# A change to a kernel

A Trainium2 kernel in Tile for eight cores. Each change is traced through the code before it is run; then its result is given, and at the end why.

## The inputs

From the reference program:

~~~python
D_MODEL = 1024
BATCH = 1
SEQ = 512
DEPTH = 1
ATTN_GROUPS = ((128, 1), (512, 4), (2048, 16))
N_ATTN_GROUPS = len(ATTN_GROUPS)
HEADS_PER_GROUP = 6
ATTN_HEADS = N_ATTN_GROUPS * HEADS_PER_GROUP
HEAD_DIM = 64
ATTN_WIDTH = ATTN_HEADS * HEAD_DIM
ATTN_OUT_WIDTH = HEADS_PER_GROUP * HEAD_DIM
REL_BUCKETS = 32
REL_MAX_DISTANCE = 2048
POOL_WINDOWS = (2, 4, 8, 16)
POOL_WIDTH = D_MODEL
POOL_GROUP = POOL_WIDTH // len(POOL_WINDOWS)
SSD_INNER = D_MODEL
SSD_HEAD_DIM = 64
SSD_HEADS = SSD_INNER // SSD_HEAD_DIM
SSD_GROUPS = 2
SSD_STATE = 128
SSD_CONV = 4
SSD_CHUNK = 128
SSD_XBC = SSD_INNER + 2 * SSD_GROUPS * SSD_STATE
D_FF = 2816
FFN_CONV = 3
N_BRANCH = 3
NORM_EPS = 1e-6
IN_SPLIT_SIZES = (ATTN_WIDTH, ATTN_WIDTH, ATTN_WIDTH, POOL_WIDTH, SSD_INNER, SSD_XBC, SSD_HEADS, N_BRANCH * D_MODEL)
IN_WIDTH = sum(IN_SPLIT_SIZES)
kernel_name = "hybrid_gated_dilattn_pool_ssd_trunk"
~~~

The reference program's inputs, by name, type and shape, before any split over the cores:

~~~text
x: bfloat16 [1, 512, 1024]
rel_bias: bfloat16 [32, 18]
ln1_g: bfloat16 [1, 1024]
w_in: bfloat16 [1, 1024, 10128]
b_gate: bfloat16 [1, 3072]
w_a: bfloat16 [1, 384, 1024]
pool_w: bfloat16 [1, 4, 256, 256]
pool_scale: bfloat16 [1, 1024]
w_b: bfloat16 [1, 1024, 1024]
ssd_conv_w: bfloat16 [1, 4, 1536]
ssd_conv_b: bfloat16 [1, 1536]
ssd_dt_bias: bfloat16 [1, 16]
ssd_a_log: bfloat16 [1, 16]
ssd_d: bfloat16 [1, 16]
ssd_norm_w: bfloat16 [1, 1024]
w_c: bfloat16 [1, 1024, 1024]
w_o: bfloat16 [1, 1024, 1024]
ln2_g: bfloat16 [1, 1024]
ffn_w_up: bfloat16 [1, 1024, 5632]
ffn_conv_w: bfloat16 [1, 3, 5632]
ffn_conv_b: bfloat16 [1, 5632]
ffn_w_down: bfloat16 [1, 2816, 1024]
final_g: bfloat16 [1024]
~~~

## The kernel

This version passes the check below. Parts that the changes do not touch are left out, as marked.

~~~python
import math
from contextlib import ExitStack
import numpy as np
import ml_dtypes
import concourse.bass as bass
from concourse import mybir
BF = mybir.dt.bfloat16
F32 = mybir.dt.float32
ALU = mybir.AluOpType
ACT = mybir.ActivationFunctionType
AX = mybir.AxisListType
GROUPS = [list(range(8))]
EPS = 1e-6
NEG = -1.0e30
BUCKETS = 32
MAXDIST = 2048
KT = 8
TOK = 512
OWN = 64
def input_shard_spec():
    eight = ("core_a", "core_b", "hbm")
    return {
        "b_gate": (None, eight),
        "ssd_dt_bias": (None, eight),
        "ssd_a_log": (None, eight),
        "ssd_d": (None, eight),
        "ffn_w_down": (None, eight, None),
    }
def _bucket(dist):
    half = BUCKETS // 2
    nf = np.maximum(dist, 1).astype(np.float32)
    large = half + (np.log(nf / np.float32(half)) / np.float32(math.log(MAXDIST / half))
                    * np.float32(BUCKETS - half)).astype(np.int32)
    return np.where(dist < half, dist, np.minimum(large, BUCKETS - 1))
# ... lines 35 to 48 left out
def _pool_bands():
    out = np.zeros((4, 128, 272), np.float32)
    k = np.arange(128)[:, None]
    t = np.arange(128)[None, :]
    for gi, w in enumerate((2, 4, 8, 16)):
        inside = ((t - k) >= 0) & ((t - k) < w)
        out[gi, :, 0:128] = inside / np.minimum(t + 1, w) - (t == k)
        out[gi, :, 128:256] = inside / w - (t == k)
        far = t[:, :16] + 128 - k
        out[gi, :, 256:272] = ((far >= 0) & (far < w)) / w
    return out.astype(ml_dtypes.bfloat16)
def kernel(tc, ins, outs):
    nc = tc.nc
    pid = nc.partition_id()
    hh = pid // 4
    res = pid % 4
    ds = bass.ds
    def mm(out, lhsT, rhs, start=True, stop=True):
        nc.tensor.matmul(out, lhsT, rhs, start=start, stop=stop)
    onehot_d = nc.inline_tensor(_bias_onehot(), name="bias_onehot")
    side_d = nc.inline_tensor(np.repeat(np.eye(2, dtype=np.float32), 64, axis=0), name="side")
    bands_d = nc.inline_tensor(_pool_bands(), name="pool_bands")
    scr = nc.dram_tensor("bias_rows", [6 * 1536], BF)
    ET = mybir.EngineType
    with ExitStack() as outer:
        outer.enter_context(tc.manual_schedule(engines={ET.PE, ET.Activation, ET.SP}))
        sb = outer.enter_context(tc.sbuf_pool(name="sb", bufs=1))
        psp = outer.enter_context(tc.psum_pool(name="ps", bufs=8))
        ctx = ExitStack()
        cur = [sb]
        def T(shape, dt, name):
            return cur[0].tile(shape, dt, name=name)
        def PS(shape=(128, 512), dt=F32, name="ps"):
            return psp.tile(list(shape), dt, name=name, tag="ps")
        pw = T([128, 4, 2, 256], BF, "pw")
        wb = T([128, KT, 1024], BF, "wb")
        wc = T([128, KT, 1024], BF, "wc")
        wa = T([96, 4, 1024], BF, "wa")
        wo = T([128, KT, 1024], BF, "wo")
        snd_p = T([128, 8, OWN], BF, "snd_p")
        snd_s = T([128, 8, OWN], BF, "snd_s")
        snd_a = T([96, 2, 8, 16], BF, "snd_a")
        snd_g = T([128, 8, 3, OWN], BF, "snd_g")
        ident = T([128, 128], BF, "ident")
        ones = T([128, 128], BF, "ones")
        mhalf = T([128, 4], F32, "mhalf")
        epsc = T([128, 1], F32, "epsc")
        pv = T([128, 64], F32, "pv")
        frow = T([8, 352], BF, "frow")
        rp = T([128, 8, OWN], BF, "rp")
        rs = T([128, 8, OWN], BF, "rs")
        ra = T([96, 8, 2, 16], BF, "ra")
        rg = T([128, 8, 3, OWN], BF, "rg")
        warm = T([128, 4], F32, "warm")
        sq = T([128, KT, OWN], BF, "sq")
        ysw = T([128, KT, OWN], BF, "ysw")
        ysn = T([128, 2, 4, OWN], BF, "ysn")
        nrm = T([128, 2, OWN], F32, "nrm")
        qT = T([128, KT, OWN], BF, "qT")
        xoT = T([128, KT, OWN], BF, "xoT")
        t1 = T([128, KT, OWN], F32, "t1")
        t2 = T([128, KT, OWN], F32, "t2")
        blank = T([128, 512], BF, "blank")
        p1 = ctx.enter_context(tc.sbuf_pool(name="p1", bufs=1))
        cur[0] = p1
        def table(func):
            nc.scalar.activation(warm[:, 1:2], warm[:, 0:1], func)
        def exchange(dst, src, pattern):
            with tc.collective(replica_groups=GROUPS, shared_outs=[dst[:]], sems=1) as cc:
                inc = cc.remote_dma_broadcast_einops(dst[:], src[:], remote_sem=cc.sems[0], rearrange=pattern)
                cc.wait_inc(cc.sems[0], inc, acquire=[dst[:]])
        def share(dst, src, pattern):
            with tc.collective(replica_groups=GROUPS, shared_outs=[d for d in dst], sems=len(dst)) as cc:
                incs = [cc.remote_dma_broadcast_einops(d, o, remote_sem=cc.sems[n], repeat=pattern)
                        for n, (d, o) in enumerate(zip(dst, src))]
                for n, d in enumerate(dst):
                    cc.wait_inc(cc.sems[n], incs[n], acquire=[d])
        def heat(n):
            hp = PS()
            for _ in range(n):
                mm(hp[:], ones[:], blank[:])
        SYNC = mybir.DependencyInfo(mybir.DependencyClass.Sync, mybir.DependencyReason.DATA)
        paced = []
        def load(out, in_, depth=2):
            d = nc.sync.dma_start(out=out, in_=in_)
            if len(paced) >= depth:
                tc.add_manual_dep(d.ins, paced[-depth].ins.name, SYNC, reason="paced loads")
            paced.append(d)
            return d
        xin = T([128, 4, 1024], BF, "xin")
        rows1 = T([8, 128], BF, "rows1")
        tab = T([33, 18], BF, "tab")
        nc.scalar.dma_start(out=rows1[:], in_=ins["ln1_g"][0].rearrange("(k p) -> k p", p=128))
        for t in range(4):
            nc.sync.dma_start(out=xin[:, t, :], in_=ins["x"][0, t * 128:(t + 1) * 128, :])
        W = ins["w_in"][0].rearrange("(k p) c -> p k c", p=128)
# ... lines 145 to 152 left out
        Pall = xin[:].rearrange("p a b -> p (a b)")[:, 0:2304].rearrange("p (a b c) -> p a b c", a=3, b=6)
        nc.sync.dma_start(out=tab[0:32, :], in_=ins["rel_bias"][:, :])
        load(wpd[:, :, 0:128], W[:, :, ds(pid * 128 + 3456, 128)], 9)
        load(wpd[:, :, 128:130], W[:, :, ds(pid * 2 + 7040, 2)], 9)
        nc.sync.dma_start(out=onehot[:], in_=onehot_d[ds(res, 1), :, :].rearrange("o p c -> (o p) c"))
        load(wtri[:], W[:, :, ds(pid * 384, 384)], 9)
        load(wssd[:, :, 128:256], W[:, :, ds((pid // 2) * 128 + 6528, 128)])
        load(wssd[:, :, 0:128], W[:, :, ds(pid * 128 + 5504, 128)])
        load(wssd[:, :, 256:384], W[:, :, ds(pid * 128 + 4480, 128)])
        load(wv2[:], W[:, :, ds(hh * 192 + 2304 + 768, 256)])
        load(wgt[:], W[:, :, ds(pid * 384 + 7056, 384)])
        load(pw[:], ins["pool_w"][0].rearrange("g (k p) d -> p g k d", p=128))
        anti8 = T([128, 128], BF, "anti8")
        tri = T([128, 128], BF, "tri")
        tgt = T([128, 128], BF, "tgt")
        negm = T([128, 4, 128], BF, "negm")
        nc.vector.memset(warm[:], 1.0)
        nc.vector.memset(epsc[:], EPS)
        nc.vector.memset(ident[:], 0.0)
        nc.vector.memset(blank[:], 0.0)
        nc.vector.memset(ones[:], 1.0)
        nc.vector.memset(anti8[:], 0.0)
        nc.vector.memset(tri[:], 1.0)
        nc.vector.memset(tgt[:], 1.0)
        nc.vector.memset(negm[:], 0.0)
        nc.vector.memset(mhalf[:], -0.5)
        nc.vector.memset(tab[32:33, :], NEG)
        table(ACT.Sqrt)
        nc.gpsimd.affine_select(out=ident[:], in_=ident[:], compare_op=ALU.not_equal, fill=1.0, base=0,
                                pattern=[[-1, 128]], channel_multiplier=1)
        rows = T([16, 128], BF, "rows")
        rows2 = T([35, 128], BF, "rows2")
        head2 = T([128, 3, 2], BF, "head2")
        bands = T([128, 272], BF, "bands")
        nc.gpsimd.dma_start(out=rows[0:4, :], in_=ins["ssd_conv_w"][0][:, ds(pid * 128, 128)])
        nc.gpsimd.dma_start(out=rows[4:8, :], in_=ins["ssd_conv_w"][0][:, ds((pid // 2) * 128 + 1024, 128)])
        nc.gpsimd.dma_start(out=rows[8:9, :], in_=ins["ssd_conv_b"][:, ds(pid * 128, 128)])
        nc.gpsimd.dma_start(out=rows[9:10, :], in_=ins["ssd_conv_b"][:, ds((pid // 2) * 128 + 1024, 128)])
        nc.gpsimd.dma_start(out=head2[:, 0, :], in_=ins["ssd_dt_bias"][0].partition_broadcast(128))
        nc.gpsimd.dma_start(out=bands[:], in_=bands_d[ds(pid // 2, 1), :, :].rearrange("o p c -> (o p) c"))
        nc.gpsimd.affine_select(out=tgt[:], in_=tgt[:], compare_op=ALU.is_gt, fill=0.0, base=0,
                                pattern=[[-1, 128]], channel_multiplier=1)
        nc.gpsimd.affine_select(out=tri[:], in_=tri[:], compare_op=ALU.is_ge, fill=0.0, base=0,
                                pattern=[[1, 128]], channel_multiplier=-1)
        nc.gpsimd.affine_select(out=negm[:], in_=negm[:], compare_op=ALU.is_ge, fill=NEG, base=0,
                                pattern=[[0, 4], [1, 128]], channel_multiplier=-1)
        nc.gpsimd.affine_select(out=anti8[:], in_=anti8[:], compare_op=ALU.not_equal, fill=8.0, base=-127,
                                pattern=[[1, 128]], channel_multiplier=1)
        nc.gpsimd.dma_start(out=head2[:, 1, :], in_=ins["ssd_a_log"][0].partition_broadcast(128))
        for h in range(2):
            nc.gpsimd.dma_start(out=head2[64 * h:64 * h + 64, 2, 0:1], in_=ins["ssd_d"][0, h:h + 1].partition_broadcast(64))
        side = T([128, 1], F32, "side")
        nc.gpsimd.dma_start(out=side[:], in_=side_d[:, ds(hh, 1)])
        nc.gpsimd.dma_start(out=rows2[32:35, :], in_=ins["b_gate"][0].rearrange("(k p) -> k p", p=128))
        M = T([128, 2, 512], BF, "M")
        sgs_all = T([128, 2, 512], F32, "sgs_all")
        ss = T([128, 4], F32, "ss")
        rstd = T([128, 4], F32, "rstd")
        uTp = T([128, KT, TOK + 3], BF, "uTp")
        nc.vector.memset(uTp[:, :, 0:3], 0.0)
        uT = uTp[:, :, 3:TOK + 3]
        g1_ps = PS([128, 1024], BF)
        nc.tensor.transpose(g1_ps[:, 0:8], rows1[:], ident[0:8, 0:8])
        G1 = T([128, 8], F32, "G1")
        nc.vector.tensor_copy(G1[:], g1_ps[:, 0:8])
        dgs = [T([128, 128], BF, f"dg{t}") for t in range(4)]
        with tc.manual_schedule(engines={ET.DVE}):
            def square(t):
                if t % 2 == 0:
                    nc.vector.scalar_tensor_tensor(sgs_all[:].rearrange("p a b -> p (a b)"), xin[:, t, :], 1.0, xin[:, t, :],
                                                   op0=ALU.mult, op1=ALU.mult, accum_out=ss[:, t:t + 1])
                else:
                    nc.scalar.activation(M[:].rearrange("p a b -> p (a b)"), xin[:, t, :], ACT.Square, accum_out=ss[:, t:t + 1])
            def root(t):
                nc.scalar.activation(rstd[:, t:t + 1], ss[:, t:t + 1], ACT.Sqrt, bias=epsc[:], scale=1.0 / 1024)
                nc.vector.reciprocal(rstd[:, t:t + 1], rstd[:, t:t + 1])
                nc.vector.tensor_scalar(dgs[t][:], ident[:], rstd[:, t:t + 1], None, op0=ALU.mult)
            def flip(t):
                for half in range(2):
                    up = PS(name="ups")
                    for k in range(4):
                        kk = half * 4 + k
                        mm(up[:, k * 128:(k + 1) * 128], xin[:, t, kk * 128:(kk + 1) * 128], dgs[t][:])
                    dst = uT[:, half * 4:half * 4 + 4, t * 128:(t + 1) * 128]
                    if half == 0 or t == 3:
                        nc.vector.tensor_tensor(dst, up[:].rearrange("p (k j) -> p k j", k=4),
# ... lines 239 to 267 left out
        pv_ps = PS([128, 1024], BF)
        nc.tensor.transpose(pv_ps[:, 0:10], rows[0:10, :], ident[0:10, 0:10])
        nc.vector.tensor_copy(pv[:, 0:10], pv_ps[:, 0:10])
        cdiag = T([128, 8, 128], BF, "cdiag")
        for c in range(3):
            bp = PS()
            if c < 2:
                mm(bp[0:6, :], tab[:, 0:6], onehot[:, c * 512:c * 512 + 512])
            else:
                for g in (1, 2):
                    mm(bp[0:6, (g - 1) * 256:g * 256], tab[:, 6 * g:6 * g + 6], onehot[:, (3 + g) * 256:(4 + g) * 256])
            put = nc.scalar.copy if c == 0 else nc.vector.tensor_copy
            put(frows[:, :, 2 * c:2 * c + 2].rearrange("p m b -> p b m"), bp[0:6, :].rearrange("p (b m) -> p b m", b=2))
        nc.gpsimd.dma_start(out=scr[:].rearrange("(a b) -> a b", b=1536), in_=frows.rearrange("p m b -> p (m b)"))
        for n, name in enumerate(("pool_scale", "ssd_norm_w", "ln2_g", "final_g")):
            src = ins[name] if name == "final_g" else ins[name][0]
            nc.gpsimd.dma_start(out=rows2[n * 8:n * 8 + 8, :], in_=src.rearrange("(k p) -> k p", p=128))
        for s in range(2):
            nc.gpsimd.dma_start(out=frow[s * 4:s * 4 + 3, :], in_=ins["ffn_conv_w"][0][:, ds(pid * 352 + s * 2816, 352)])
            nc.gpsimd.dma_start(out=frow[s * 4 + 3:s * 4 + 4, :], in_=ins["ffn_conv_b"][:, ds(pid * 352 + s * 2816, 352)])
        snd_q = T([128, 2, 4, 2, 128], BF, "snd_q")
        rq = T([128, 8, 2, 128], BF, "rq")
        bca = T([128, 8, 256], BF, "bca")
        kall = T([128, 8, 256], BF, "kall")
        vall = T([128, 8, 192], BF, "vall")
        ebs, Ls = [], []
        nc.scalar.copy(uTr[:].unsqueeze(3), uv[:, :, :, ds(res, 1)])
        outer.enter_context(tc.manual_schedule(engines={ET.Pool}))
        hand = ctx.enter_context(tc.manual_schedule(engines={ET.DVE}))
        legs = outer.enter_context(ExitStack())
        cc = legs.enter_context(tc.collective(replica_groups=GROUPS, sems=8, shared_outs=[
            t[:] for t in (rq, bca, kall, vall, rp, rs, rg, ra)]))
        sent = {}
        def send(n, dst, src, **pattern):
            sent[n] = (cc.remote_dma_broadcast_einops(dst, src, remote_sem=cc.sems[n], **pattern), dst)
        def take(n):
            cc.wait_inc(cc.sems[n], sent[n][0], acquire=[sent[n][1]])
        def tri_proj(b, dsts):
            qp = PS()
            for k in range(KT):
                mm(qp[:], wtri[:, k, b * 128:(b + 1) * 128], uT[:, k, :], start=k == 0, stop=k == KT - 1)
            for n, (h, at) in enumerate(dsts):
                put = nc.scalar.copy if (b + n) % 2 else nc.vector.tensor_copy
                done = put(snd_q[:, h, :, at, :], qp[:].rearrange("p (j r) -> p r j", r=4))
            return done
        tri_proj(0, ((0, 0),))
        d32 = T([128, 1], F32, "d32")
# ... lines 315 to 318 left out
        abf = T([128, 4, 2], BF, "abf")
        nc.vector.tensor_tensor(abf[:], dt[:], A2[:].unsqueeze(1).to_broadcast([128, 4, 2]), op=ALU.mult)
        aflat = abf[:].rearrange("p c h -> p (c h)")
        for i in range(4, 8):
            nc.vector.tensor_scalar(cdiag[:, i, :], ident[:], pv[:, i:i + 1], None, op0=ALU.mult)
        tri_proj(1, ((0, 1), (1, 1)))
        tp = PS()
        mm(tp[:, 0:8], tgt[:], aflat)
        mm(tp[:, 8:16], ones[:], aflat)
        mm(tp[:, 16:24], tri[:], aflat)
        dec = T([128, 2, 4, 2], F32, "dec")
        nc.scalar.activation(dec[:].rearrange("p a c h -> p (a c h)"), tp[:, 0:16], ACT.Exp)
        acs = T([128, 4, 2], F32, "acs")
        nc.vector.tensor_copy(acs[:].rearrange("p c h -> p (c h)"), tp[:, 16:24])
        for i in range(4):
            nc.vector.tensor_scalar(cdiag[:, i, :], ident[:], pv[:, i:i + 1], None, op0=ALU.mult)
        paced.append(tri_proj(2, ((1, 0),)))
        send(0, rq[:], snd_q[:].rearrange("p h r b j -> p (h r) b j"), rearrange="R p S b j -> S p R b j")
        bias = T([128, 3, 128, 6], BF, "bias")
        v = scr[:][ds(hh * 6144 + 6, 16)]
        load(bias[:, 0:2], bass.AP(v.tensor, v.offset, [[6, 128], [1536, 2], [1, 768]]), 1)
        v = scr[:][ds(hh * 1536 + 3072 + 6, 16)]
        load(bias[:, 2], bass.AP(v.tensor, v.offset, [[6, 128], [1, 768]]), 2)
        bcs_ps, sgs_ps = [], []
        for h in range(2):
            bc = PS()
            for c in range(4):
                mm(bc[:, c * 128:(c + 1) * 128], abf[:, c, h:h + 1].to_broadcast([128, 128]), tri[:])
            sg = PS()
            mm(sg[:], ident[:], negm[:].rearrange("p c l -> p (c l)"), start=True, stop=False)
            for c in range(4):
                mm(sg[:, c * 128:(c + 1) * 128], abf[:, c, h:h + 1].to_broadcast([128, 128]), tri[:], start=False, stop=c == 3)
            bcs_ps.append(bc)
            sgs_ps.append(sg)
        for h in range(2):
            nc.vector.tensor_tensor(sgs_all[:, h, :].rearrange("p (c l) -> p c l", c=4), sgs_ps[h][:].rearrange("p (c l) -> p c l", c=4),
                                    acs[:, :, h].unsqueeze(2).to_broadcast([128, 4, 128]), op=ALU.subtract)
            eb = T([128, 512], BF, f"eb{h}")
            nc.scalar.activation(eb[:], bcs_ps[h][:], ACT.Exp)
            L = T([128, 512], BF, f"L{h}")
# ... lines 359 to 365 left out
        BC = T([128, 2, 512], BF, "BC")
# ... lines 367 to 397 left out
        nc.vector.tensor_copy(V2[:, 0:128], vp[:, ds(hh * 64, 128)])
        nc.vector.tensor_copy(V2[:, 128:192], vp[:, ds(hh * -128 + 128, 64)])
        cp = PS()
        for j in range(4):
            mm(cp[:], cdiag[:, j, :], pre[:, j:j + 512], start=j == 0, stop=j == 3)
        nc.scalar.activation(xs[:], cp[:], ACT.Silu, bias=pv[:, 8:9])
        vtp = PS([128, 1024], BF)
        for n in range(4):
            nc.tensor.transpose(vtp[:, n * 128:(n + 1) * 128], rq[:, 6 + n // 2, n % 2, :], ident[:])
        vtv = vtp[:, 0:512].rearrange("p (v b j) -> p v b j", v=2, b=2)
        nc.vector.tensor_copy(vt[:, :, 0:128], vtv[:, :, 0, :])
        last_vt = nc.vector.tensor_copy(vt[:, :, 128:192], vtv[:, :, 1, ds(hh * 64, 64)])
        send(3, vall[:], vt[:, 0, :], repeat="R p f -> S p R f")
        qm = T([128, 3, 128], BF, "qm")
        nc.vector.tensor_scalar(qm[:], rq[:, 0:3, 1, :], side[:], None, op0=ALU.mult)
        zp = PS()
        for k in range(KT):
            mm(zp[:], wssd[:, k, 256:384], uT[:, k, :], start=k == 0, stop=k == KT - 1)
        nc.scalar.activation(zs[:], zp[:], ACT.Silu)
        pv2_ps = PS([128, 1024], BF)
        nc.tensor.transpose(pv2_ps[:, 0:35], rows2[:], ident[0:35, 0:35])
        nc.vector.tensor_copy(pv[:, 15:50], pv2_ps[:, 0:35])
        PSC, NW, G2, GF, BG = (pv[:, 15:23], pv[:, 23:31], pv[:, 31:39], pv[:, 39:47], pv[:, 47:50])
        bgh = T([128, 3], F32, "bgh")
        nc.vector.tensor_scalar(bgh[:], BG, 0.5, None, op0=ALU.mult)
        xop = PS()
        for k in range(KT):
            mm(xop[:, k * 64:(k + 1) * 64], xin[:, ds(pid // 2, 1), k * 128:(k + 1) * 128].rearrange("p o c -> p (o c)"),
               ident[:, ds((pid % 2) * 64, 64)])
        nc.scalar.copy(xoT[:].rearrange("p k j -> p (k j)"), xop[:])
        paced.append(last_vt)
        for dst, name in ((wb, "w_b"), (wc, "w_c")):
            src = ins[name][0].rearrange("(k p) d -> p k d", p=128)
            for k in range(0, KT, 2):
                load(dst[:, k:k + 2, :], src[:, k:k + 2, :], 1 if name == "w_b" and k == 0 else 2)
        A = ins["w_a"][0]
        load(wa[:, 0:2, :], A[0:192, :].rearrange("(q p) d -> p q d", p=96))
        load(wa[:, 2, :], A[256:352, :])
        load(wa[0:32, 3, :], A[352:384, :], 3)
        load(wa[32:96, 3, :], A[192:256, :], 4)
        src = ins["w_o"][0].rearrange("(k p) d -> p k d", p=128)
        for k in range(0, KT, 2):
            load(wo[:, k:k + 2, :], src[:, k:k + 2, :], 4 if k == 0 else 2)
        take(1)
        nc.vector.tensor_copy(BC[:].rearrange("p b (r j) -> p b r j", r=2),
                              bca[:].rearrange("p (b q) j -> p b q j", b=2)[:, :, ds(hh * 2, 2), :])
        xT, BT, CT = xs[:], BC[:, 0, :], BC[:, 1, :]
        xtp = PS([128, 1024], BF)
        for c in range(4):
            nc.tensor.transpose(xtp[:, c * 128:(c + 1) * 128], xT[:, c * 128:(c + 1) * 128], ident[:])
        xc = T([128, 4, 2, 64], BF, "xc")
        nc.vector.tensor_tensor(xc[:], xtp[:, 0:512].rearrange("p (c h q) -> p c h q", c=4, h=2),
                                dt[:].unsqueeze(3).to_broadcast([128, 4, 2, 64]), op=ALU.mult)
        btp = PS([128, 1024], BF)
        for c in range(3):
            nc.tensor.transpose(btp[:, c * 128:(c + 1) * 128], BT[:, c * 128:(c + 1) * 128], ident[:])
        cbp = PS()
        for c in range(4):
            s = slice(c * 128, (c + 1) * 128)
            mm(cbp[:, s], BT[:, s], CT[:, s])
        k0s = T([128, 4, 256], BF, "k0s")
        v0s = T([128, 4, 192], BF, "v0s")
        take(2)
        xcd = T([128, 3, 2, 64], BF, "xcd")
        nc.vector.tensor_tensor(xcd[:], xc[:, 0:3], dec[:, 0, 0:3, :].unsqueeze(3).to_broadcast([128, 3, 2, 64]), op=ALU.mult)
        Btok = T([128, 3, 128], BF, "Btok")
        nc.scalar.copy(Btok[:].rearrange("p c n -> p (c n)"), btp[:, 0:384])
        CE = T([128, 2, 512], BF, "CE")
# ... lines 466 to 469 left out
        table(ACT.Exp)
        def gate_proj(i):
            gp = PS()
            for k in range(KT):
                mm(gp[:], wgt[:, k, i * 128:(i + 1) * 128], uT[:, k, :], start=k == 0, stop=k == KT - 1)
            th = T([128, 512], BF, f"th{i}")
            nc.scalar.activation(th[:], gp[:], ACT.Tanh, bias=bgh[:, i:i + 1], scale=0.5)
            return th
        def gate_half(i, th):
            return nc.vector.tensor_scalar(snd_g[:, :, i, :], th[:].rearrange("p (s j) -> p s j", s=8), 0.5, 0.5,
                                           op0=ALU.mult, op1=ALU.add)
# ... lines 481 to 483 left out
        th = gate_proj(0)
# ... lines 485 to 497 left out
        def qblk(g, i):
            return rq[64 * i:64 * i + 64, g, 0, :] if i < 2 else qm[:, g, :]
        def kblk(g, i):
            return rq[64 * i:64 * i + 64, 3 + g, 0, :] if i < 2 else rq[:, 3 + g, 1, :]
        rl = T([128, 3], F32, "rl")
        l2 = T([128, 3, 2], F32, "l2")
        def scores(i):
# ... lines 505 to 517 left out
            P = Pall[:, i]
# ... lines 519 to 522 left out
        def p_transpose(i):
            ptp = PS([128, 1024], BF)
            for b in range(6):
                nc.tensor.transpose(ptp[:, b * 128:(b + 1) * 128], Pall[:, i, b, :], ident[:])
            PT = PTall[:, i]
            nc.vector.tensor_copy(PT.rearrange("p a b -> p (a b)"), ptp[:, 0:768])
            return PT
        def pv_mm(i, PT):
            for b in range(6):
                if b < 4:
                    rhs = v0s[:, b, 64 * i:64 * i + 64]
                else:
                    rhs = vt[:, 1, 64 * i:64 * i + 64] if b == 4 else V2[:, 64 * i:64 * i + 64]
                mm(ops[:, i * 64:(i + 1) * 64], PT[:, b, :], rhs, start=b == 0, stop=b == 5)
        scores(0)
        scores(1)
        scores(2)
        gate_half(0, th)
        yp = PS()
        for h in range(2):
            for c in range(4):
                s = slice(c * 128, (c + 1) * 128)
                o = yp[64 * h:64 * h + 64, s]
                mm(o, xc[:, c, h, :], M[:, h, s], start=True, stop=c == 0)
                if c:
                    mm(o, prev[:, c - 1, h, :], CE[:, h, s], start=False, stop=True)
        yf = T([128, 512], F32, "yf")
        nc.vector.scalar_tensor_tensor(yf[:], xT, d32[:], yp[:], op0=ALU.mult, op1=ALU.add)
        nc.vector.tensor_tensor(snd_s[:].rearrange("p a b -> p (a b)"), yf[:], zs[:], op=ALU.mult)
        send(5, rs[:], snd_s[:], rearrange="R p S j -> S p R j")
        th = gate_proj(1)
        PT0 = p_transpose(0)
        PT1 = p_transpose(1)
        PT2 = p_transpose(2)
        gate_half(1, th)
        qp = PS()
        for g in range(4):
            for m in range(2):
                for k in range(2):
                    o = (g * 2 + m) * 64
                    mm(qp[:, o:o + 64], pw[:, g, k, m * 128:(m + 1) * 128], rp[:, g * 2 + k, :], start=k == 0, stop=k == 1)
        ops = PS()
        pv_mm(0, PT0)
        pv_mm(1, PT1)
        nc.vector.tensor_tensor(rl[:], l2[:, :, 0], l2[:, :, 1], op=ALU.add)
        nc.vector.reciprocal(rl[:], rl[:])
        pv_mm(2, PT2)
        On = T([128, 3, 64], BF, "On")
        nc.vector.tensor_tensor(On[:], ops[:, 0:192].rearrange("p (i q) -> p i q", i=3),
                                rl[:].unsqueeze(2).to_broadcast([128, 3, 64]), op=ALU.mult)
        gp = PS()
        for k in range(3):
            mm(gp[:], wgt[:, k, 256:384], uT[:, k, :], start=k == 0, stop=False)
        otp = PS([128, 1024], BF)
        onf = On[:].rearrange("p i q -> p (i q)")
        for a in range(2):
            nc.tensor.transpose(otp[0:96, a * 128:(a + 1) * 128], onf[:, a * 96:(a + 1) * 96], ident[:])
        for k in range(3, KT):
            mm(gp[:], wgt[:, k, 256:384], uT[:, k, :], start=False, stop=k == KT - 1)
        th = T([128, 512], BF, "th2")
        nc.scalar.activation(th[:], gp[:], ACT.Tanh, bias=bgh[:, 2:3], scale=0.5)
        done_a = nc.vector.tensor_copy(snd_a[:].rearrange("p a s j -> p (a s j)"), otp[0:96, 0:256])
        send(7, ra[:], snd_a[:], rearrange="R p a S j -> S p R a j")
        gate_half(2, th)
        send(6, rg[:], snd_g[:], rearrange="R p S i j -> S p R i j")
        take(5)
        take(6)
        take(7)
        nc.scalar.activation(sq[:], rs[:], ACT.Square)
        table(ACT.Sqrt)
        def bc8(v):
            return v.unsqueeze(2).to_broadcast([128, KT, OWN])
        def p8(ps):
            return ps[:].rearrange("p (k j) -> p k j", k=KT)
        nc.vector.tensor_tensor(qT[:], p8(qp), bc8(PSC), op=ALU.mult)
        nps = PS()
        for g in range(2):
            for k in range(4):
                mm(nps[:, g * 64:(g + 1) * 64], ones[:], sq[:, g * 4 + k, :], start=k == 0, stop=k == 3)
        nc.scalar.activation(nrm[:].rearrange("p g j -> p (g j)"), nps[:, 0:128], ACT.Sqrt, bias=epsc[:], scale=1.0 / 512)
        nc.vector.tensor_tensor(ysw[:], rs[:], bc8(NW), op=ALU.mult)
        nc.vector.reciprocal(nrm[:], nrm[:])
        nc.vector.tensor_tensor(ysn[:], ysw[:].rearrange("p (g k) j -> p g k j", g=2),
                                nrm[:].unsqueeze(2).to_broadcast([128, 2, 4, OWN]), op=ALU.mult)
        ybp = PS()
        for m in range(8):
            for k in range(KT):
                mm(ybp[:, m * 64:(m + 1) * 64], wb[:, k, m * 128:(m + 1) * 128], qT[:, k, :], start=k == 0, stop=k == KT - 1)
        gate = rg[:].rearrange("p r i j -> p (r i) j")
        nc.vector.tensor_tensor(t1[:], p8(ybp), gate[:, 8:16, :], op=ALU.mult)
        ycp = PS()
        for m in range(8):
            for k in range(KT):
                mm(ycp[:, m * 64:(m + 1) * 64], wc[:, k, m * 128:(m + 1) * 128], ysn[:, k // 4, k % 4, :],
                   start=k == 0, stop=k == KT - 1)
        nc.vector.tensor_tensor(t2[:], p8(ycp), gate[:, 16:24, :], op=ALU.mult)
        nc.vector.tensor_tensor(t1[:], t1[:], t2[:], op=ALU.add)
        legs.close()
        ctx.close()
        cur[0] = outer.enter_context(tc.sbuf_pool(name="p2", bufs=1, reuse_waits="tile"))
        y = T([128, 8, 512], BF, "y")
        za = T([128, 8, 512], BF, "za")
        wup = T([128, KT, 704], BF, "wup")
        wdn = T([128, 3, 1024], BF, "wdn")
        wu = ins["ffn_w_up"][0].rearrange("(k p) c -> p k c", p=128)
        paced.append(done_a)
        load(wup[:, :, 0:352], wu[:, :, ds(pid * 352, 352)], 1)
        def p4(ps):
            return ps[:, 0:256].rearrange("p (k j) -> p k j", k=4)
        HALF = (slice(0, 4), slice(4, 8))
        wop = [PS() for q in range(4)]
        QRT = [slice(2 * q, 2 * q + 2) for q in range(4)]
        def p2(ps):
            return ps[:, 0:128].rearrange("p (k j) -> p k j", k=2)
        for q in range(4):
            mm(wop[q][:, 0:128], ident[:], xoT[:, QRT[q]].rearrange("p k j -> p (k j)"), start=True, stop=False)
        t0 = T([128, KT, OWN], F32, "t0")
        mg = T([128, KT, OWN], BF, "mg")
        for a in range(2):
            yap = PS()
            for m in range(4):
                for q in range(4):
                    mm(yap[:, m * 64:(m + 1) * 64], wa[:, q, (4 * a + m) * 128:(4 * a + m + 1) * 128],
                       ra[:, (q // 2) * 4:(q // 2) * 4 + 4, q % 2, :].rearrange("p r j -> p j r"), start=q == 0, stop=q == 3)
            nc.vector.tensor_tensor(t0[:, HALF[a]], p4(yap), gate[:, HALF[a], :], op=ALU.mult)
            nc.vector.tensor_tensor(mg[:, HALF[a]], t0[:, HALF[a]], t1[:, HALF[a]], op=ALU.add)
        x1 = T([128, KT, OWN], F32, "x1")
        sq1 = T([128, KT, OWN], BF, "sq1")
        x1g = T([128, KT, OWN], BF, "x1g")
        xga = [T([128, 8, 2, OWN], BF, f"xga{q}") for q in range(4)]
        nr1 = T([128, OWN], F32, "nr1")
        rbc = T([128, 8, OWN], F32, "rbc")
        for kh in range(2):
            for q in range(4):
                for m in range(2):
                    for k in range(4 * kh, 4 * kh + 4):
                        mm(wop[q][:, m * 64:(m + 1) * 64], wo[:, k, (2 * q + m) * 128:(2 * q + m + 1) * 128], mg[:, k, :],
                           start=False, stop=k == KT - 1 and m == 1)
        n1p = PS()
        with tc.collective(replica_groups=GROUPS, shared_outs=[t[:] for t in xga] + [rbc[:]], sems=5) as cc:
            incs = []
            for q in range(4):
                nc.vector.tensor_tensor(x1g[:, QRT[q]], p2(wop[q]), G2[:, QRT[q]].unsqueeze(2).to_broadcast([128, 2, OWN]), op=ALU.mult)
                nc.scalar.activation(sq1[:, QRT[q]], p2(wop[q]), ACT.Square)
                incs.append(cc.remote_dma_broadcast_einops(xga[q][:], x1g[:, QRT[q]], remote_sem=cc.sems[q], repeat="R p k j -> S p R k j"))
                for k in (2 * q, 2 * q + 1):
                    mm(n1p[:, 0:64], ones[:], sq1[:, k, :], start=k == 0, stop=k == KT - 1)
            nc.scalar.activation(nr1[:], n1p[:, 0:64], ACT.Sqrt, bias=epsc[:], scale=1.0 / 1024)
            table(ACT.Silu)
            last_u2 = nc.vector.reciprocal(nr1[:], nr1[:])
            incs.append(cc.remote_dma_broadcast_einops(rbc[:], nr1[:], remote_sem=cc.sems[4], repeat="R p j -> S p R j"))
            for q in range(4):
                cc.wait_inc(cc.sems[q], incs[q], acquire=[xga[q][:]])
            cc.wait_inc(cc.sems[4], incs[4], acquire=[rbc[:]])
        for q in range(4):
            put = nc.scalar.copy(x1[:, QRT[q]], p2(wop[q]))
# ... lines 679 to 684 left out
        WID = (128, 128, 96)
# ... lines 686 to 694 left out
        def up_mm(i, s, q):
            wd = WID[i]
            if q == 0:
                ups[i, s] = PS()
            for k in range(2):
                kk = 2 * q + k
                mm(ups[i, s][0:wd, :], wup[:, kk, s * 352 + i * 128:s * 352 + i * 128 + wd], xga[q][:, :, k, :],
                   start=kk == 0, stop=kk == KT - 1)
# ... lines 703 to 708 left out
        def scale_up(i, s):
            wd = WID[i]
            H = Hs[i, s]
            nc.vector.tensor_tensor(H[0:wd, 2:514], ups[i, s][0:wd, :], rb[0:wd], op=ALU.mult)
            nc.scalar.activation(cs[1, i, s][0:wd], H[0:wd, 1:513], ACT.Copy, scale=w(i, s, 1))
            nc.gpsimd.tensor_scalar(cs[2, i, s][0:wd], H[0:wd, 2:514], w(i, s, 2), w(i, s, 3), op0=ALU.mult, op1=ALU.add)
        def tap0(i, s, act=False):
            wd = WID[i]
            if act:
                nc.scalar.activation(cs[0, i, s][0:wd], Hs[i, s][0:wd, 0:512], ACT.Copy, scale=w(i, s, 0))
            else:
                nc.vector.tensor_scalar(cs[0, i, s][0:wd], Hs[i, s][0:wd, 0:512], w(i, s, 0), None, op0=ALU.mult)
        def add(i, s, j):
            a, b = cs[j, i, s][0:WID[i]], cs[j + 1, i, s][0:WID[i]]
            nc.vector.tensor_tensor(b, a, b, op=ALU.add)
        def silu(i):
            nc.scalar.activation(sls[i][0:WID[i]], cs[2, i, 0][0:WID[i]], ACT.Silu)
        def glu(i):
            wd = WID[i]
            nc.vector.tensor_tensor(hT[0:wd, i, :], sls[i][0:wd], cs[2, i, 1][0:wd], op=ALU.mult)
# ... lines 729 to 772 left out
        def down(m, i):
            wd = WID[i]
            mm(dps[m][:], wdn[0:wd, i, m * 128:(m + 1) * 128], hT[0:wd, i, :], start=i == 0, stop=i == 2)
# ... lines 776 to 795 left out
        def gather(n):
            rd = PS()
            for c in range(8):
                mm(rd[:, 0:128], ident[:], rcv[n][:, c].rearrange("p d j -> p (d j)"), start=c == 0, stop=c == 7)
            sl2 = slice(2 * n, 2 * n + 2)
            nc.vector.tensor_tensor(x2[:, sl2], rd[:, 0:128].rearrange("p (d j) -> p d j", d=2), x1[:, sl2], op=ALU.add)
            nc.scalar.activation(sq2[:, sl2], x2[:, sl2], ACT.Square)
            nc.vector.tensor_tensor(zf[:, sl2], x2[:, sl2], GF[:, sl2].unsqueeze(2).to_broadcast([128, 2, OWN]), op=ALU.mult)
# ... lines 804 to 818 left out
        def roots():
            for side in range(2):
                p = slice(64 * side, 64 * side + 64)
                nc.scalar.activation(r2[p], s2p[side][p, 0:1], ACT.Sqrt, bias=epsc[p], scale=1.0 / 1024)
            nc.vector.reciprocal(r2[:], r2[:])
# ... lines 824 to 828 left out
        with tc.collective(replica_groups=GROUPS, shared_outs=[t[:] for t in rcv] + [d for d, _ in pieces], sems=9) as cc:
            incs = [cc.remote_dma_broadcast_einops(rcv[n][:], part[n][:], remote_sem=cc.sems[n],
                                                   rearrange="R p d S j -> S p R d j") for n in range(4)]
            for n in range(4):
                cc.wait_inc(cc.sems[n], incs[n], acquire=[rcv[n][:]])
            gather(0)
            gather(1)
# ... lines 836 to 845 left out
            for n in (0, 1, 2, 4, 3):
                cc.wait_inc(cc.sems[4 + n], incs[n], acquire=[pieces[n][0]])
        ov = outs[0][0].rearrange("(c p) (h d) -> h p c d", p=64, h=2)
        for h in range(2):
# ... lines 850 to 860 left out
~~~

## The check

Each version is built for the chip and then run in the instruction-level simulator with its race detector on. The run must end, and the outputs must be finite and agree with the reference within bounds. A version can fail by a data race, a semaphore race, a deadlock, NaN or inf, wrong values, a read of memory that it has not written, or a refusal by the build. The simulator fills memory that was never written with NaN and refuses most reads of bytes that still belong to an earlier tile. Tile gives a tile its slot at its first write; tiles of one tag take their slots in the order in which the code first writes them, while other ready work may be reordered; a deadlock over slots is found when the kernel is built. The race detector takes semaphore waits and drains, with what follows from them, as order. Queue order serves between TensorE's matmuls and transposes, except in the row-tile case below; on another engine it does not order a compute instruction's write after an earlier compute instruction's read, whatever the distance. It also counts as data races, when nothing orders them, two engines on one PSUM bank and 32-partition quadrant, reads included; two matmuls from different row tiles of one tiling mode into one bank and quadrant; and two Pool instructions in which different Q7 cores both read or both write the same 16 partitions, the cores being counted from each operand's start partition. A wait on an engine's compute instruction covers its earlier compute instructions. Most reads of SBUF or PSUM bytes last written under another tensor's name are refused, padding included.

## Change 1, to the kernel above

~~~diff
--- before.py
+++ after.py
@@ -81,7 +81,10 @@
         def PS(shape=(128, 512), dt=F32, name="ps"):
             return psp.tile(list(shape), dt, name=name, tag="ps")
         pw = T([128, 4, 2, 256], BF, "pw")
-        wb = T([128, KT, 1024], BF, "wb")
+        wb = T([128, KT, 128], BF, "wb")
+        qall = T([128, 8, KT, OWN], BF, "qall")
+        snd_y = T([128, 8, OWN], BF, "snd_y")
+        ry = T([128, 8, OWN], BF, "ry")
         wc = T([128, KT, 1024], BF, "wc")
         wa = T([96, 4, 1024], BF, "wa")
         wo = T([128, KT, 1024], BF, "wo")
@@ -91,7 +94,6 @@
         snd_g = T([128, 8, 3, OWN], BF, "snd_g")
         ident = T([128, 128], BF, "ident")
         ones = T([128, 128], BF, "ones")
-        mhalf = T([128, 4], F32, "mhalf")
         epsc = T([128, 1], F32, "epsc")
         pv = T([128, 64], F32, "pv")
         frow = T([8, 352], BF, "frow")
@@ -108,6 +110,8 @@
         xoT = T([128, KT, OWN], BF, "xoT")
         t1 = T([128, KT, OWN], F32, "t1")
         t2 = T([128, KT, OWN], F32, "t2")
+        yw = T([128, KT, OWN], F32, "yw")
+        mg = T([128, KT, OWN], BF, "mg")
         blank = T([128, 512], BF, "blank")
         p1 = ctx.enter_context(tc.sbuf_pool(name="p1", bufs=1))
         cur[0] = p1
@@ -175,7 +179,6 @@
         nc.vector.memset(tri[:], 1.0)
         nc.vector.memset(tgt[:], 1.0)
         nc.vector.memset(negm[:], 0.0)
-        nc.vector.memset(mhalf[:], -0.5)
         nc.vector.memset(tab[32:33, :], NEG)
         table(ACT.Sqrt)
         nc.gpsimd.affine_select(out=ident[:], in_=ident[:], compare_op=ALU.not_equal, fill=1.0, base=0,
@@ -204,6 +207,9 @@
         side = T([128, 1], F32, "side")
         nc.gpsimd.dma_start(out=side[:], in_=side_d[:, ds(hh, 1)])
         nc.gpsimd.dma_start(out=rows2[32:35, :], in_=ins["b_gate"][0].rearrange("(k p) -> k p", p=128))
+        bias = T([128, 3, 128, 6], BF, "bias")
+        for j in range(1, 4):
+            nc.gpsimd.memset(bias[32 * j:32 * j + 32, :, 128 - 32 * j:128, :], NEG)
         M = T([128, 2, 512], BF, "M")
         sgs_all = T([128, 2, 512], F32, "sgs_all")
         ss = T([128, 4], F32, "ss")
@@ -295,8 +301,8 @@
         outer.enter_context(tc.manual_schedule(engines={ET.Pool}))
         hand = ctx.enter_context(tc.manual_schedule(engines={ET.DVE}))
         legs = outer.enter_context(ExitStack())
-        cc = legs.enter_context(tc.collective(replica_groups=GROUPS, sems=8, shared_outs=[
-            t[:] for t in (rq, bca, kall, vall, rp, rs, rg, ra)]))
+        cc = legs.enter_context(tc.collective(replica_groups=GROUPS, sems=10, shared_outs=[
+            t[:] for t in (rq, bca, kall, vall, rp, rs, rg, ra, qall, ry)]))
         sent = {}
         def send(n, dst, src, **pattern):
             sent[n] = (cc.remote_dma_broadcast_einops(dst, src, remote_sem=cc.sems[n], **pattern), dst)
@@ -334,11 +340,14 @@
             nc.vector.tensor_scalar(cdiag[:, i, :], ident[:], pv[:, i:i + 1], None, op0=ALU.mult)
         paced.append(tri_proj(2, ((1, 0),)))
         send(0, rq[:], snd_q[:].rearrange("p h r b j -> p (h r) b j"), rearrange="R p S b j -> S p R b j")
-        bias = T([128, 3, 128, 6], BF, "bias")
-        v = scr[:][ds(hh * 6144 + 6, 16)]
-        load(bias[:, 0:2], bass.AP(v.tensor, v.offset, [[6, 128], [1536, 2], [1, 768]]), 1)
-        v = scr[:][ds(hh * 1536 + 3072 + 6, 16)]
-        load(bias[:, 2], bass.AP(v.tensor, v.offset, [[6, 128], [1, 768]]), 2)
+        for j in range(4):
+            lo, wid = 32 * j, 128 - 32 * j
+            p = slice(lo, lo + 32)
+            v = scr[:][ds(hh * 6144 + 6 + 6 * lo, 16)]
+            w2 = scr[:][ds(hh * 1536 + 3072 + 6 + 6 * lo, 16)]
+            b2 = [nc.sync.dma_start(out=bias[p, 0:2, 0:wid, :], in_=bass.AP(v.tensor, v.offset, [[6, 32], [1536, 2], [1, 6 * wid]])),
+                  nc.sync.dma_start(out=bias[p, 2, 0:wid, :], in_=bass.AP(w2.tensor, w2.offset, [[6, 32], [1, 6 * wid]]))]
+        paced.extend(b2)
         bcs_ps, sgs_ps = [], []
         for h in range(2):
             bc = PS()
@@ -426,10 +435,10 @@
                ident[:, ds((pid % 2) * 64, 64)])
         nc.scalar.copy(xoT[:].rearrange("p k j -> p (k j)"), xop[:])
         paced.append(last_vt)
-        for dst, name in ((wb, "w_b"), (wc, "w_c")):
-            src = ins[name][0].rearrange("(k p) d -> p k d", p=128)
-            for k in range(0, KT, 2):
-                load(dst[:, k:k + 2, :], src[:, k:k + 2, :], 1 if name == "w_b" and k == 0 else 2)
+        load(wb[:], ins["w_b"][0].rearrange("(k p) d -> p k d", p=128)[:, :, ds(pid * 128, 128)], 1)
+        src = ins["w_c"][0].rearrange("(k p) d -> p k d", p=128)
+        for k in range(0, KT, 2):
+            load(wc[:, k:k + 2, :], src[:, k:k + 2, :], 2)
         A = ins["w_a"][0]
         load(wa[:, 0:2, :], A[0:192, :].rearrange("(q p) d -> p q d", p=96))
         load(wa[:, 2, :], A[256:352, :])
@@ -550,17 +559,23 @@
         nc.vector.scalar_tensor_tensor(yf[:], xT, d32[:], yp[:], op0=ALU.mult, op1=ALU.add)
         nc.vector.tensor_tensor(snd_s[:].rearrange("p a b -> p (a b)"), yf[:], zs[:], op=ALU.mult)
         send(5, rs[:], snd_s[:], rearrange="R p S j -> S p R j")
-        th = gate_proj(1)
-        PT0 = p_transpose(0)
-        PT1 = p_transpose(1)
-        PT2 = p_transpose(2)
-        gate_half(1, th)
         qp = PS()
         for g in range(4):
             for m in range(2):
                 for k in range(2):
                     o = (g * 2 + m) * 64
                     mm(qp[:, o:o + 64], pw[:, g, k, m * 128:(m + 1) * 128], rp[:, g * 2 + k, :], start=k == 0, stop=k == 1)
+        def bc8(v):
+            return v.unsqueeze(2).to_broadcast([128, KT, OWN])
+        def p8(ps):
+            return ps[:].rearrange("p (k j) -> p k j", k=KT)
+        nc.vector.tensor_tensor(qT[:], p8(qp), bc8(PSC), op=ALU.mult)
+        send(8, qall[:], qT[:], repeat="R p k j -> S p R k j")
+        th = gate_proj(1)
+        PT0 = p_transpose(0)
+        PT1 = p_transpose(1)
+        PT2 = p_transpose(2)
+        gate_half(1, th)
         ops = PS()
         pv_mm(0, PT0)
         pv_mm(1, PT1)
@@ -579,22 +594,15 @@
             nc.tensor.transpose(otp[0:96, a * 128:(a + 1) * 128], onf[:, a * 96:(a + 1) * 96], ident[:])
         for k in range(3, KT):
             mm(gp[:], wgt[:, k, 256:384], uT[:, k, :], start=False, stop=k == KT - 1)
+        take(5)
+        nc.scalar.activation(sq[:], rs[:], ACT.Square)
         th = T([128, 512], BF, "th2")
         nc.scalar.activation(th[:], gp[:], ACT.Tanh, bias=bgh[:, 2:3], scale=0.5)
         done_a = nc.vector.tensor_copy(snd_a[:].rearrange("p a s j -> p (a s j)"), otp[0:96, 0:256])
         send(7, ra[:], snd_a[:], rearrange="R p a S j -> S p R a j")
         gate_half(2, th)
         send(6, rg[:], snd_g[:], rearrange="R p S i j -> S p R i j")
-        take(5)
-        take(6)
-        take(7)
-        nc.scalar.activation(sq[:], rs[:], ACT.Square)
         table(ACT.Sqrt)
-        def bc8(v):
-            return v.unsqueeze(2).to_broadcast([128, KT, OWN])
-        def p8(ps):
-            return ps[:].rearrange("p (k j) -> p k j", k=KT)
-        nc.vector.tensor_tensor(qT[:], p8(qp), bc8(PSC), op=ALU.mult)
         nps = PS()
         for g in range(2):
             for k in range(4):
@@ -604,19 +612,38 @@
         nc.vector.reciprocal(nrm[:], nrm[:])
         nc.vector.tensor_tensor(ysn[:], ysw[:].rearrange("p (g k) j -> p g k j", g=2),
                                 nrm[:].unsqueeze(2).to_broadcast([128, 2, 4, OWN]), op=ALU.mult)
+        take(8)
         ybp = PS()
-        for m in range(8):
-            for k in range(KT):
-                mm(ybp[:, m * 64:(m + 1) * 64], wb[:, k, m * 128:(m + 1) * 128], qT[:, k, :], start=k == 0, stop=k == KT - 1)
+        for k in range(KT):
+            mm(ybp[:], wb[:, k, :], qall[:, :, k, :], start=k == 0, stop=k == KT - 1)
+        nc.scalar.copy(snd_y[:].rearrange("p s j -> p (s j)"), ybp[:])
+        send(9, ry[:], snd_y[:], rearrange="R p S j -> S p R j")
+        take(6)
+        take(7)
         gate = rg[:].rearrange("p r i j -> p (r i) j")
-        nc.vector.tensor_tensor(t1[:], p8(ybp), gate[:, 8:16, :], op=ALU.mult)
-        ycp = PS()
-        for m in range(8):
-            for k in range(KT):
-                mm(ycp[:, m * 64:(m + 1) * 64], wc[:, k, m * 128:(m + 1) * 128], ysn[:, k // 4, k % 4, :],
-                   start=k == 0, stop=k == KT - 1)
-        nc.vector.tensor_tensor(t2[:], p8(ycp), gate[:, 16:24, :], op=ALU.mult)
-        nc.vector.tensor_tensor(t1[:], t1[:], t2[:], op=ALU.add)
+        def p4(ps):
+            return ps[:, 0:256].rearrange("p (k j) -> p k j", k=4)
+        HALF = (slice(0, 4), slice(4, 8))
+        t0 = t2
+        for a in range(2):
+            yap = PS()
+            for m in range(4):
+                for q in range(4):
+                    mm(yap[:, m * 64:(m + 1) * 64], wa[:, q, (4 * a + m) * 128:(4 * a + m + 1) * 128],
+                       ra[:, (q // 2) * 4:(q // 2) * 4 + 4, q % 2, :].rearrange("p r j -> p j r"), start=q == 0, stop=q == 3)
+            nc.vector.tensor_tensor(t0[:, HALF[a]], p4(yap), gate[:, HALF[a], :], op=ALU.mult)
+        take(9)
+        nc.vector.tensor_tensor(t1[:], ry[:], gate[:, 8:16, :], op=ALU.mult)
+        nc.vector.tensor_tensor(t1[:], t0[:], t1[:], op=ALU.add)
+        t3 = yw
+        for a in range(2):
+            ycp = PS()
+            for m in range(4):
+                for k in range(KT):
+                    mm(ycp[:, m * 64:(m + 1) * 64], wc[:, k, (4 * a + m) * 128:(4 * a + m + 1) * 128], ysn[:, k // 4, k % 4, :],
+                       start=k == 0, stop=k == KT - 1)
+            nc.vector.tensor_tensor(t3[:, HALF[a]], p4(ycp), gate[:, 16 + 4 * a:20 + 4 * a, :], op=ALU.mult)
+            nc.vector.tensor_tensor(mg[:, HALF[a]], t3[:, HALF[a]], t1[:, HALF[a]], op=ALU.add)
         legs.close()
         ctx.close()
         cur[0] = outer.enter_context(tc.sbuf_pool(name="p2", bufs=1, reuse_waits="tile"))
@@ -627,25 +654,12 @@
         wu = ins["ffn_w_up"][0].rearrange("(k p) c -> p k c", p=128)
         paced.append(done_a)
         load(wup[:, :, 0:352], wu[:, :, ds(pid * 352, 352)], 1)
-        def p4(ps):
-            return ps[:, 0:256].rearrange("p (k j) -> p k j", k=4)
-        HALF = (slice(0, 4), slice(4, 8))
         wop = [PS() for q in range(4)]
         QRT = [slice(2 * q, 2 * q + 2) for q in range(4)]
         def p2(ps):
             return ps[:, 0:128].rearrange("p (k j) -> p k j", k=2)
         for q in range(4):
             mm(wop[q][:, 0:128], ident[:], xoT[:, QRT[q]].rearrange("p k j -> p (k j)"), start=True, stop=False)
-        t0 = T([128, KT, OWN], F32, "t0")
-        mg = T([128, KT, OWN], BF, "mg")
-        for a in range(2):
-            yap = PS()
-            for m in range(4):
-                for q in range(4):
-                    mm(yap[:, m * 64:(m + 1) * 64], wa[:, q, (4 * a + m) * 128:(4 * a + m + 1) * 128],
-                       ra[:, (q // 2) * 4:(q // 2) * 4 + 4, q % 2, :].rearrange("p r j -> p j r"), start=q == 0, stop=q == 3)
-            nc.vector.tensor_tensor(t0[:, HALF[a]], p4(yap), gate[:, HALF[a], :], op=ALU.mult)
-            nc.vector.tensor_tensor(mg[:, HALF[a]], t0[:, HALF[a]], t1[:, HALF[a]], op=ALU.add)
         x1 = T([128, KT, OWN], F32, "x1")
         sq1 = T([128, KT, OWN], BF, "sq1")
         x1g = T([128, KT, OWN], BF, "x1g")
~~~

### Trace

1. Hunks in order.
- `wb` shrinks to [128,8,128]; `qall`, `snd_y`, `ry` enter pool `sb`.
- `mhalf` and its memset go.
- `yw`, `mg` enter `sb`.
- `bias` is made earlier in `p1`, with three Pool memsets.
- The collective has 10 semaphores and two more shared outputs.
- The two bias loads become eight SP DMAs; `paced` gets the last pair.
- `wb` loads 128 columns; `wc` keeps four loads.
- `qp`, `bc8`, `p8` and `qT` move ahead of `gate_proj(1)`, with `send(8)`.
- `take(5)` and `sq` move ahead of the third tanh.
- The `ybp` product is split over cores, with `send(9)`; `take(6)` and `take(7)` move down.
- `yap`, `t0`, `mg` and a halved `ycp` now precede `legs.close()`; the old block in `p2` goes.

2. Space in `sb`, bytes per partition. `wb` goes from 16384 to 2048, so -14336. Added: `qall` 8192, `snd_y` 1024, `ry` 1024, `yw` 2048, `mg` 1024, together 13312. The net is -1024 before `mhalf`. `bias` is 3·128·6·2 = 4608 in the same pool as before. `p2` loses `t0` and `mg`. Space does not grow.

3. Do the bias writes cover the tile? At j=0 the DMAs fill partitions 0:32, m 0:128, with no memset. At j=1, partitions 32:64 get m 0:96 by DMA and `128 - 32 * j` = 96:128 by memset. At j=3, partitions 96:128 get 0:32 and 32:128. Rows 0:2 and 2 together make all three. No byte is missing, and no memset byte meets a DMA byte.

4. Does each DMA take the old elements? Formerly partition p read scr offset 6+6p. Now block j starts at 6+6·lo and steps 6 over 32 partitions, so p = lo+p' reads 6+6p again. For j=3, hh=1 the start is 6144+6+576 = 6726, and the last element is 6726+186+1536+191 = 8639, below 9216. For wid=32 the out run is 32·6 = 192 contiguous elements, equal to `6 * wid`. Counts agree.

5. Is NEG the right value in the memset corner? There p+m >= 128, so the row index p+m+1 is at least 129. `anti8` holds 8.0 where k+m=127, which makes query q = 127-p if it is used as the flip; index = 128-q+m >= 129 then means m > q. Queries and keys are split by residue mod 4, so the distance in tokens is at most -4+3 = -1, a future key. Future keys need the mask row, which `tab[32:33, :]` sets to NEG. `_bias_onehot` and `scores` are left out, so this rests on the printed layout; under it the values match, bf16 rounding included.

6. Pool memsets start at partitions 32, 64 and 96. Does a Q7 clash arise? Counted from the start, core 0 takes 32-47 in j=1, whereas in the affine selects from partition 0, core 2 takes 32-47. Those selects write `tgt`, `tri`, `negm`, `anti8` and `ident`; the memsets write only `bias`, and the three memsets are disjoint in partitions. No byte is touched by two Q7 cores. The Trainium skill's hazard is a Pool instruction reading what another core wrote, and memsets read nothing. The check counts bare partitions rather than bytes, so such a pair needs an order here; whether Tile gives it one stays the one residual doubt. Readers of `bias` are on another engine and receive Tile waits on the memsets and on all DMAs.

7. Pacing. The new bias DMAs have no manual dependency. The old one waited on `tri_proj(2)`'s copy, which says nothing about the Pool DMA that writes `scr`; the order on `scr` was always Tile's data dependency, and it remains. `bias` is a fresh tile, so nothing else is guarded. After `paced.append(last_vt)`, the `wb` load with depth 1 waits on `last_vt`, and the first `wc` load with depth 2 does too. `wb`, `wc` and `wa` are persistent tiles written for the first time.

8. `qp` moves ahead. It reads `rp` and `pw`. No `take(4)` is printed between the new place and the old one, so it lies in unprinted lines before both. PSC comes from `pv[:, 15:23]`, written after the `rows2` transpose, earlier. `qT` releases `qp` at once, where it used to hold a bank across `ops`, `gp` and `otp`; live banks fall.

9. Could the Pool order deadlock across cores? The printed order is send 5, send 8, take 5, send 7, send 6, take 8, send 9, take 6, take 7, take 9. Each take waits on sends that every core issues earlier: send 5 needs `snd_s`, send 8 needs `qT`, neither of which depends on a later take. Send 7 follows take 5, met by sends 5. Send 9 needs `ybp` and its ACT copy; `ybp` needs take 8 and `wb`. Take 9 needs send 9 everywhere. On ACT, `sq` before the third tanh waits on take 5 only. No cycle.

10. Semaphores: indices 8 and 9 are inside `sems=10`, and each leg has its own. `sent[8]` and `sent[9]` are set before their takes, with `acquire` on `qall` and `ry`. Both are listed in `shared_outs`, and no other code uses them.

11. Values of the split product. `qall[p,R,k,j]` is core R's `qT[p,k,j]`. On core c, `ybp[:, s*64+j]` sums over k `wb[:, k, :]` (columns 128c onwards) against `qall[:, :, k, :]`, eight groups of 64 = 512 columns, one fp32 bank. `send(9)` gives core S `ry[p,R,j]`, output dimension 128R+p for its own token j. That equals the former `p8(ybp)[:, k=R]`, and `gate[:, 8:16, :]` matches. The extra bf16 rounding is small. Start at k=0 and stop at k=7 span the whole output.

12. Tail. `t0 = t2` is written in halves from `yap`. `ra` and `rg` are read after takes 7 and 6. `t1` = `ry`·gate, then t0+t1. Halves of `ycp` use gates 16:20 and 20:24, `wc` columns 0:512 and 512:1024. `mg` = yc part + t1, the same three-term sum. Each `yap` and `ycp` half fills 256 columns, groups opened and closed one after another, so a later clear meets only finished sums. VectorE reads of these banks wait on the matmuls, and every tensor_tensor has at most one PSUM input. Every bank is released before `wop` takes four.

13. Removed names: `t0`, `mg`, `p4` and `HALF` are defined earlier; later `mg` reads use the `sb` tile, which survives `ctx.close()`. `mhalf` has no other printed reader.

14. Weighing: values, semaphores, slots and space close. The riskiest new access is the off-zero Pool memset of `bias`, `bias[32 * j:32 * j + 32, :, 128 - 32 * j:128, :]`; a data race there is the runner-up. The forecast is a pass.

Verdict before the run: it passes the check (chance of passing: 74 in 100).

### Result

The version passed the check.

## Why change 1 passed

A near version failed with a data race:

~~~text
concourse.bass_interp.WorkerRaceCondition: Worker process crashed during simulation: 1 (exit code 1), 2 (exit code 1), 3 (exit code 1), 4 (exit code 1), 5 (exit code 1), 7 (exit code 1), 8 (exit code 1)
Worker 1 raised bass_rust.RaceCondition: Multi-core race on rs_127: prior op issued by core 0, current op issued by core 0 (detected on core 0)
READ(rs_127) without proper synchronization with prior op WRITE(rs_127) that updates collective_5_88 to 2, but this READ only waited on collective_5_88 >= 0.
[cut]
~~~

From that version to this one:

~~~diff
--- before.py
+++ after.py
@@ -595,9 +595,9 @@
         for k in range(3, KT):
             mm(gp[:], wgt[:, k, 256:384], uT[:, k, :], start=False, stop=k == KT - 1)
+        take(5)
         nc.scalar.activation(sq[:], rs[:], ACT.Square)
         th = T([128, 512], BF, "th2")
         nc.scalar.activation(th[:], gp[:], ACT.Tanh, bias=bgh[:, 2:3], scale=0.5)
         done_a = nc.vector.tensor_copy(snd_a[:].rearrange("p a s j -> p (a s j)"), otp[0:96, 0:256])
-        take(5)
         send(7, ra[:], snd_a[:], rearrange="R p a S j -> S p R a j")
         gate_half(2, th)
@@ -610,6 +610,7 @@
         nc.scalar.activation(nrm[:].rearrange("p g j -> p (g j)"), nps[:, 0:128], ACT.Sqrt, bias=epsc[:], scale=1.0 / 512)
         nc.vector.tensor_tensor(ysw[:], rs[:], bc8(NW), op=ALU.mult)
+        nc.vector.reciprocal(nrm[:], nrm[:])
         nc.vector.tensor_tensor(ysn[:], ysw[:].rearrange("p (g k) j -> p g k j", g=2),
-                                nrm[:].unsqueeze(2).to_broadcast([128, 2, 4, OWN]), op=ALU.divide)
+                                nrm[:].unsqueeze(2).to_broadcast([128, 2, 4, OWN]), op=ALU.mult)
         take(8)
         ybp = PS()
~~~

The easiest place to break was the early read of `rs`. The change moves `nc.scalar.activation(sq[:], rs[:], ACT.Square)` ahead of the third tanh, and `rs` is filled by pushes from all eight cores. `take(5)` expands to `cc.wait_inc(cc.sems[n], sent[n][0], acquire=[sent[n][1]])`, which executes nothing itself; it makes this core's later accesses of `rs` wait for the announced count, each sender's push adding 2, 16 in all. A read written above it gets no such wait.

The near version had exactly that: the Square stood above `take(5)`. The message says the READ of `rs_127` "only waited on collective_5_88 >= 0", against a WRITE that updates it to 2. The message names the buffer and not the instruction, but the Square is the only printed read of `rs` above `take(5)` in that version, so the pair is the Square against a push of `send(5, rs[:], ...)`. Here `take(5)` is the line directly above the Square, so both it and the later `ysw` product wait. The parent kernel was protected by `take(5)` before its Square too.

The other received buffers keep this order: `take(8)` before `qall` is read, `take(6)` and `take(7)` before `gate` and `ra`, `take(9)` before `ry`. The rule comes from the tools' settled behaviour and the message. The second difference, `ALU.divide` against a reciprocal and `ALU.mult`, is not tied to this message; its own effect is not run.

On a chip. No chip run of this version is shown, and a pass in the simulator leaves that open.

The trace in hindsight. Steps 9 and 10 decide it, but the trace passes quickly over the moved `rs` read and names the `bias` memset as riskiest.

Step 9: "On ACT, `sq` before the third tanh waits on take 5 only" holds as the step means it, among the takes: the Square also follows earlier ACT work in the manual order, but the remote wait it adds is take 5's. The no-cycle finding stands, since send 5 precedes it on every core.

Step 13: "`mhalf` has no other printed reader" holds.

Steps 2 to 4 and 11 recount correctly: -14336 + 13312 = -1024, last `scr` element 8639.

Step 5 rests on left-out `_bias_onehot` and `scores`, step 8 on an unprinted `take(4)`. The pass settles both within the check, and step 6's doubt about the Pool memsets.

To carry over. When a read of a buffer filled by remote pushes is moved earlier, check that the `wait_inc` with that buffer in `acquire=` still stands above the read in the code.
